# A change to a kernel

A Trainium2 kernel in raw Bass. Each change is traced through the code before it is run; then its result is given, and at the end why.

## The inputs

From the reference program:

~~~python
D_MODEL = 1024
BATCH = 1
SEQ = 1024
DEPTH = 2
DEC_BATCH = 8
DEC_SEQ = 4
PAST_LEN = 2048
PAGE_SIZE = 128
HEAD_DIM = 64
SSD_HEADS = 8
SSD_INNER = SSD_HEADS * HEAD_DIM
SSD_GROUPS = 2
SSD_STATE = 64
SSD_CONV_W = 4
SSD_CONV_DIM = SSD_INNER + 2 * SSD_GROUPS * SSD_STATE
SSD_CHUNK = 128
ATT_HEADS = 4
ATT_WIDTH = ATT_HEADS * HEAD_DIM
IDX_HEADS = 4
IDX_DIM = 64
TOPK_MAX = 256
Q_BLOCK = 128
ROPE_THETA = 10000.0
CC_GROUPS = 4
CC_WIDTH = CC_GROUPS * HEAD_DIM
CC_CONV_W = 31
MIX_WIDTH = SSD_INNER + ATT_WIDTH + CC_WIDTH
D_FF = 2816
FFN_CONV_W = 3
ALPHA = (2 * DEPTH) ** 0.25
BETA = (8 * DEPTH) ** -0.25
EPS = 1e-5
IN_SIZES = (SSD_INNER, SSD_CONV_DIM, SSD_HEADS,
            ATT_WIDTH, ATT_WIDTH, ATT_WIDTH,
            IDX_HEADS * IDX_DIM, IDX_DIM, IDX_HEADS,
            2 * CC_WIDTH)
D_IN = sum(IN_SIZES)
kernel_name = 'hybrid_ssd_dsa_conformer_decoder_step'
~~~

The reference program's inputs, by name, type and shape:

~~~text
x_prompt: float32 [1, 1024, 1024]
x_sample: float32 [8, 4, 1024]
cache_k: float32 [160, 2, 128, 4, 64]
cache_v: float32 [160, 2, 128, 4, 64]
cache_kidx: float32 [160, 2, 128, 64]
page_table: int32 [8, 16]
state_ssm: float32 [8, 2, 8, 64, 64]
state_ssd_conv: float32 [8, 2, 3, 768]
state_cc_conv: float32 [8, 2, 30, 256]
state_ffn_conv: float32 [8, 2, 2, 5632]
ln0_g: float32 [1024]
ln0_b: float32 [1024]
w_in: float32 [2, 1024, 2892]
ssd_conv_w: float32 [2, 4, 768]
ssd_conv_b: float32 [2, 768]
ssd_dt_bias: float32 [2, 8]
ssd_a_log: float32 [2, 8]
ssd_d: float32 [2, 8]
ssd_norm_g: float32 [2, 512]
cc_conv_w: float32 [2, 31, 256]
cc_conv_b: float32 [2, 256]
cc_ln_g: float32 [2, 256]
cc_ln_b: float32 [2, 256]
w_out: float32 [2, 1024, 1024]
ln1_g: float32 [2, 1024]
ln1_b: float32 [2, 1024]
ffn_w_up: float32 [2, 1024, 5632]
ffn_conv_w: float32 [2, 3, 5632]
ffn_conv_b: float32 [2, 5632]
ffn_w_down: float32 [2, 2816, 1024]
ln2_g: float32 [2, 1024]
ln2_b: float32 [2, 1024]
~~~

## The kernel

This version passes the check below. Parts that the changes do not touch are left out, as marked.

~~~python
from contextlib import ExitStack
import numpy as np
import concourse.bass as bass
from concourse import mybir
F32 = mybir.dt.float32
I32 = mybir.dt.int32
BF16 = mybir.dt.bfloat16
F16 = mybir.dt.float16
F32R = mybir.dt.float32r
ALU = mybir.AluOpType
ACT = mybir.ActivationFunctionType
AX = mybir.AxisListType
D_MODEL, SEQ, DEPTH, DEC_BATCH, DEC_SEQ, PAST_LEN, PAGE = 1024, 1024, 2, 8, 4, 2048, 128
HEAD, SSD_HEADS, SSD_STATE, SSD_W = 64, 8, 64, 4
SSD_INNER = SSD_HEADS * HEAD
SSD_CONV = SSD_INNER + 4 * SSD_STATE
ATT_HEADS, IDX_HEADS, TOPK = 4, 4, 256
CC_WIDTH, CC_W, D_FF, FFN_W = 256, 31, 2816, 3
ALPHA, EPS = (2 * DEPTH) ** 0.25, 1e-5
P = 128
NS = DEC_BATCH * DEC_SEQ
TOK = SEQ + NS
KT = D_MODEL // P
PAGES = PAST_LEN // PAGE
NCHUNK = SEQ // P
FF = D_FF // P
FG = 4
GROUPS = -(-FF // FG)
# ... lines 29 to 34 stand in the diff
COLS = [(0, 512), (512, 512), (SEQ, NS)]
T_KI, T_QI, T_XBC, T_GATE, T_GLU, T_Z, T_K, T_Q, T_V = 0, 1, 3, 9, 11, 13, 17, 19, 21
N_IN = 23
DT_ROW, WI_ROW = 64, 96
# ... lines 39 to 43 left out
V_SSDW, V_SSDB = _cols(6 * SSD_W), _cols(6)
V_CCW, V_CCB, V_CCG, V_CCBE = _cols(2 * CC_W), _cols(2), _cols(2), _cols(2)
V_RMSG, V_D = _cols(4), _cols(4)
V_LN1G, V_LN1B, V_LN2G, V_LN2B = _cols(KT), _cols(KT), _cols(KT), _cols(KT)
V_FFW, V_FFB = _cols(2 * FF * FFN_W), _cols(2 * FF)
V_ALOG, V_DTB = _cols(SSD_HEADS), _cols(1)
NVEC = _at
CONSTS = {}
# ... lines 52 to 61 left out
SSD_H, SSD_S0, SSD_SEG, SSD_LEN = seg(SSD_W)
CC_H, CC_S0, CC_SEG, CC_LEN = seg(CC_W)
FFN_H, FFN_S0, FFN_SEG, FFN_LEN = seg(FFN_W)
SLOT = KT * P
NSLOT = 4
# ... lines 67 to 73 stand in the diff
        JOBS.append(("var", "cc"))
    JOBS.append(("in", _j))
    if _j - 1 in (T_K, T_K + 1, T_Q, T_Q + 1):
        JOBS.append(("rot", _j - 1))
# ... lines 78 to 84 left out
for _g in range(GROUPS):
    _end = min(2 * FG * (_g + 1) + 2, 2 * FF)
    JOBS += [("up", _i) for _i in range(_up, _end)] + [("down", _g, _j) for _j in range(KT)]
    _up = _end
JOB = {name: n for n, name in enumerate(JOBS)}
STREAM = DEC_BATCH * PAGES // 4
# ... lines 91 to 97 stand in the diff
SLOTS, ARRIVED = {}, {}
_sum = [0] * NSLOT
for _n, _name in enumerate(LOADS):
# ... lines 101 to 103 left out
SPLIT = [n for n in JOBS if n[0] in ("out", "up", "down")]
NORM_TILES = {"cc": 2, "rms": 4}
# ... lines 106 to 111 stand in the diff
LN_FIRST = {"ln0": 0, "ln1": 0, "ln2": THIRDS}
IDX_SCALE, ATT_SCALE = HEAD ** -0.5, HEAD ** -0.5
WORK_SIZE = 25584
def build(nc, xT, w_in, w_out, w_up, w_down, vec, ln0, const, pages, cache_k, cache_v, cache_kidx,
          ssm_in, ssd_in, cc_in, ffn_in, yT, kT_out, v_out, ki_out, ssm_p, ssm_s, ssd_out, cc_out, ffn_out):
    ctx = ExitStack()
    with ctx:
        def sb(name, shape, dt=F32):
            return ctx.enter_context(nc.sbuf_tensor(name, shape, dt))
        def sem(name):
            return ctx.enter_context(nc.semaphore(name))
# ... lines 123 to 126 left out
        X, X_PARTS = sb_twice("X", [P, KT, TOK])
        MIX, MIX_PARTS = sb_twice("MIX", [P, KT, TOK])
# ... lines 129 to 138 left out
        WORK, WORK_PARTS = sb_twice("WORK", [P, WORK_SIZE])
        PS = ctx.enter_context(nc.psum_tensor("PS", [P, 8 * 512], F32))
        def c(name, rows=P):
            at, w = CONSTS[name]
            return CONST[0:rows, at:at + w]
        def v(col, rows=slice(0, P)):
            return VEC[rows, col:col + 1]
        at = [0]
        def view(*dims, parts=False):
            n = int(np.prod(dims))
            a = (WORK_PARTS if parts else WORK)[:, at[0]:at[0] + n]
            at[0] += n
            assert at[0] <= WORK_SIZE, at[0]
            if len(dims) == 2:
                return a.rearrange("p (a b) -> p a b", a=dims[0])
            if len(dims) == 3:
                return a.rearrange("p (a b c) -> p a b c", a=dims[0], b=dims[1])
# ... lines 156 to 161 stand in the diff
        qi_at = at[0]
        QI = view(2, TOK)
        KID = view(TOK)
        common = at[0]
        SEL_AT, n_sel = {}, 0
# ... lines 167 to 169 left out
        SEL = view(n_sel)
        SELS = view(QKEYS + NS)
        aside = WORK[:, at[0]:at[0] + SEQ]
        ASIDE = [view(SEQ // 2).bitcast(BF16), view(SEQ // 2).bitcast(BF16)]
        TIES_SO_FAR = ASIDE[1].bitcast(F16)
        NSETS = NCHUNK - 2 + 1
        FOUND, TRIED, GREATER, SIGN, RANK, NEED, CUT = (view(NSETS) for _ in range(7))
        COUNTS = view(NSETS - 1 + 32)
        PARTS, TURNED, SUMS = view(32), view(32), view(32)
        xbc_at = at[0]
        XBC = view(6, SSD_LEN)
        rest = at[0]
        at[0] = xbc_at
# ... lines 183 to 185 left out
        at[0] = rest
        CC = view(2, CC_LEN)
        at[0] = qi_at
        ROPE2 = view(TOK)
        SSDO, CCO = view(6, SSD_H * (1 + DEC_BATCH)), view(2, CC_H * (1 + DEC_BATCH))
        ACC = [MIX[:, 4:6, :].rearrange("p a b -> p (a b)")[:, 0:CC_LEN], view(CC_LEN)]
        assert at[0] <= common
        at[0] = rest
        RELU = view(SKEYS)
        at[0] = xbc_at
# ... lines 196 to 198 left out
        assert at[0] <= rest
        spare = MIX[:, 4:6, :].rearrange("p a b -> p (a b)")
        n_qis, n_wmat = DEC_BATCH * (P + 16), QUARTERS * P
# ... lines 202 to 207 stand in the diff
        XDT, XW = view(SSD_HEADS, HEAD), view(SSD_HEADS, HEAD)
        YT = XDT.rearrange("p a b -> p (a b)").rearrange("p (t l) -> p t l", t=4)
        E2, CE = view(4, P), view(4, P)
        HP = view(4, HEAD)
        KQ = view(DEC_BATCH, 2, 32)
        assert at[0] <= common
        at[0] = rest
# ... lines 215 to 218 left out
        FRESH = view(QUADS, NS)
        IDENT16, CAUSAL16, CAUSAL16_S = (view(n // 2).bitcast(BF16) for n in (P, P, NS))
        HS = MIX[:, 4:6, :].rearrange("p a b -> p (a b)")[:, 0:DEC_BATCH * 256].rearrange(
            "p (b j d) -> p b j d", b=DEC_BATCH, j=4)
        at[0] = xbc_at
        SC = [view(SEQ) for _ in range(3)] + [aside]
        PROBT = view(4, SEQ)
        NMAX, RSUM = view(len(BLOCKS)), view(len(BLOCKS))
        REPQ = view(QUADS, P)
        SMAXES, SMAX = view(QUADS, QUARTERS + 1), view(QUADS)
        SSUMS, SSUM = view(QUADS, 2), view(QUADS)
        assert at[0] <= kept
        at[0] = qi_at
        PRT = view(PAGES + 1, P)
        OUTS = view(QUADS, 256)
        assert at[0] <= common
        at[0] = 0
# ... lines 236 to 244 left out
        at[0] = hid_at
        HIDL = view(NHID, TOK, parts=True)
        at[0] = WORK_SIZE - 10 * THIRD
        ln_at = at[0]
        TOTAL, SQUARES, SUMSQ, RSTD = view(THIRDS, THIRD), view(2, THIRD), view(2, THIRD), view(THIRDS, THIRD)
        at[0] = ln_at + THIRDS * THIRD
        FOUR_SQUARES = view(4, THIRD)
        at[0] = u_at
# ... lines 253 to 256 left out
        at[0] = wout_at
        WOUT_LOW = view(n_by_third, SLOT, parts=True)
        assert at[0] <= ln_at
        def ring(name):
            return RING[:, SLOTS[name], :]
# ... lines 262 to 265 left out
        x_loaded, vector_first_step = [sem(f"x_loaded{t}") for t in range(THIRDS)], sem("vector_first_step")
        stage_done = sem("stage_done")
        full = [sem("bank_set_full0"), sem("bank_set_full1")]
        free = [sem("bank_set_free0"), sem("bank_set_free1")]
        loaded = [sem(f"slot_loaded{s}") for s in range(NSLOT)]
        vec_loaded, hist_loaded, stored = sem("vec_loaded"), sem("hist_loaded"), sem("stored")
# ... lines 272 to 277 stand in the diff
        tot = {n: sem("third_" + n) for n in ("sum", "mean", "centred", "squared", "taken", "var", "rstd", "inverse",
                                              "scaled", "out")}
        idx_full, idx_relu, idx_added = sem("index_products"), sem("index_relu"), sem("index_added")
        tr_full, tr_used = sem("pages_turned"), sem("pages_used")
        tr_copied = [sem("even_pages_copied"), sem("odd_pages_copied")]
        kidx_apart = [sem("index_pages_loaded1"), sem("index_pages_loaded2")]
        v_used = sem("values_used")
        ssm_loaded = sem("ssm_loaded")
        k_turned, k_copied, k_used, k_fresh, k_kept = (sem(n) for n in (
            "keys_turned", "keys_copied", "keys_used", "fresh_keys_scored", "key_scores_kept"))
        ssd = {n: sem("ssd_" + n) for n in ("da", "cum", "seg", "ws", "turned", "taken", "scores", "sums", "decay",
# ... lines 289 to 319 left out
        class Steps:
            def __init__(self, eng, s):
                self.eng, self.sem, self.n = eng, s, 0
            def mark(self, ins):
                ins.then_inc(self.sem, 1)
                self.n += 1
                return self.n
            def wait(self, mark):
                self.eng.wait_ge(self.sem, mark)
            def then_wait(self, ins):
                ins.then_inc(self.sem, 1)
                self.n += 1
                self.eng.wait_ge(self.sem, self.n)
        class Stages:
            def __init__(self, eng):
                self.eng, self.n = eng, 0
            def end(self):
                self.n += 1
                self.eng.drain().then_inc(stage_done, 1)
                self.eng.wait_ge(stage_done, 4 * self.n)
        def between_layers(eng):
# ... lines 341 to 346 stand in the diff
            b = 3 * (n % 2) * 512 + first
# ... lines 348 to 363 left out
        def await_freed(eng, n):
            eng.wait_ge(free[n % 2], n // 2 + 1)
        def samples(a, seg_len, first, n):
            return a.rearrange("p (b s) -> p b s", s=seg_len)[:, :, first:first + n]
        def by_sample(a, n=DEC_SEQ):
            return a.rearrange("p (b t) -> p b t", t=n)
# ... lines 370 to 468 left out
        def _(pool):
# ... lines 470 to 475 left out
            with pool.Fori(0, DEPTH) as layer:
# ... lines 477 to 483 left out
                for t in range(6):
                    pool.memset(XBC[:, t, 0:SSD_H], 0.0)
                    pool.tensor_copy(samples(XBC[:, t, SSD_S0:], SSD_SEG, 0, SSD_H), by_sample(SSDH[:, t, :], SSD_H))
                for t in range(2):
# ... lines 488 to 503 stand in the diff
                pool.tensor_copy(IDENT16, c("ident"))
# ... lines 505 to 547 left out
        def _(pe):
# ... lines 549 to 626 left out
            with pe.Fori(0, DEPTH) as layer:
# ... lines 628 to 724 left out
                def turn_keys(k):
                    g, half = divmod(k, 2)
# ... lines 727 to 737 stand in the diff
                    quad, page = divmod(g, PAGES)
                    pe.wait_ge(k_copied, 2 * g + 2)
# ... lines 740 to 770 left out
                pe.matmul(bank(1, 512, slice(0, NS))[:, 136:144], c("block_s", NS), DA[0:NS, NCHUNK, :], start=True, stop=True
                          ).then_inc(ssd["cum"], 1)
                def open_chunk(ch):
# ... lines 774 to 779 stand in the diff
                    mm.then_inc(ssd["turned"], 1)
                    tri = c("tri_s", L)[:, 0:L] if last else c("tri")
                    mask = CAUSAL16_S[rows, 0:L] if last else CAUSAL16
# ... lines 783 to 1008 left out
        def _(act):
            def copy(dst, src):
                return act.activation(dst, src, ACT.Copy)
# ... lines 1012 to 1065 left out
            def norm(name, func, gcol, bcol, dst, params=VEC):
# ... lines 1067 to 1074 left out
                for k in range(tiles):
                    act.wait_ge(ln_mul, base + k + 1)
                    bias = 0.0 if bcol is None else params[:, bcol + k:bcol + k + 1]
                    scale = params[:, gcol + k:gcol + k + 1]
# ... lines 1079 to 1082 left out
            with act.Fori(0, DEPTH) as layer:
                between_layers(act)
                stage = Stages(act)
                step = Steps(act, scalar_step)
                act.wait_ge(vec_loaded, 16)
# ... lines 1088 to 1103 stand in the diff
                                           ACT.Identity, bias=v(V_CCB + t)).then_inc(cc_ready, 1)
                        norm_squares("cc")
                    elif name == ("var", "cc"):
                        norm("cc", ACT.Silu, V_CCG, V_CCBE, MIX[:, 6:8, :])
                    if name[0] != "in" or T_GLU <= name[1] < T_Z or name[1] >= T_V:
                        return
                    j, f = name[1], free[n % 2]
# ... lines 1111 to 1122 stand in the diff
                    else:
                        dst = (T0 if j == T_KI else QI[:, j - T_QI, :] if j < T_XBC
                               else KTL[:, j - T_K, :] if j < T_Q else QT[:, j - T_Q, :])
                        copy(dst, job_psum(n)).then_inc(f, 1)
                    if j == T_KI:
                        r = slice(DT_ROW, DT_ROW + SSD_HEADS)
                        act.wait_ge(soft_v, 1)
# ... lines 1130 to 1137 stand in the diff
                stage.end()
                def copy_turned_index(g):
                    act.wait_ge(tr_full, g + 1)
                    copy(KXT[g // half_stream][:, g % half_stream, :], bank(5 + g % 2, 2 * P)).then_inc(tr_copied[1], 1)
# ... lines 1142 to 1154 left out
                for half in range(2):
                    act.activation(
                        RELU[:, half * SEQ:(half + 1) * SEQ].rearrange("p (a o t) -> p a o t", o=2, t=P),
# ... lines 1158 to 1170 stand in the diff
                        quad, q = divmod(g // 4, QUARTERS)
                        act.wait_ge(k_used, g + 1)
                        copy(PAST[quad][:, q * QKEYS:(q + 1) * QKEYS], bank(7)).then_inc(k_kept, 1)
# ... lines 1174 to 1295 left out
        def _(dve):
# ... lines 1297 to 1348 left out
            with dve.Fori(0, DEPTH) as layer:
# ... lines 1350 to 1353 left out
                def convolve_by_taps(acc, src, taps, col, done):
                    w = acc.shape[-1]
                    step.then_wait(dve.tensor_scalar(acc, src[:, 0:w], v(col), None, ALU.mult))
                    for k in range(1, taps):
                        ins = dve.scalar_tensor_tensor(out=acc, in0=src[:, k:k + w], scalar=v(col + k), in1=acc,
                                                       op0=ALU.mult, op1=ALU.add)
                        if k < taps - 1:
                            step.then_wait(ins)
                            yield w / 960
                    ins.then_inc(done, 1)
                def convolve(*args):
                    for _ in convolve_by_taps(*args):
                        pass
                def rotate(raw, n, ROPE, scale=1.0):
                    await_full(dve, n)
                    step.then_wait(dve.scalar_tensor_tensor(out=raw, in0=raw, scalar=scale, in1=c("cos"),
                                                            op0=ALU.mult, op1=ALU.mult))
# ... lines 1371 to 1395 stand in the diff
                    elif name == ("in", T_KI):
                        r = slice(DT_ROW, DT_ROW + SSD_HEADS)
                        await_freed(dve, n)
                        step.then_wait(dve.tensor_scalar(T0[r, :], T0[r, :], v(V_DTB, r), None, ALU.add))
# ... lines 1400 to 1420 left out
                    elif name[0] == "turn":
                        await_full(dve, n)
                        for rows, ch, a, w in ((P, slice(0, NCHUNK), 0, NCHUNK * P),
# ... lines 1424 to 1426 left out
                            ins = dve.tensor_scalar(WIT[0:rows, ch, :], t[:, :, WI_ROW:WI_ROW + IDX_HEADS],
                                                    IDX_HEADS ** -0.5, None, ALU.mult)
                        ins.then_inc(free[n % 2], 1)
                    elif name[0] == "rot":
                        r = name[1]
                        await_freed(dve, JOB[("in", r)])
                        rotate(QI[:, r - T_QI, :] if r < T_XBC else KTL[:, r - T_K, :] if r < T_Q
                               else QT[:, r - T_Q, :], n, ROPE1 if r < T_XBC else ROPE2,
                               ATT_SCALE if T_Q <= r < T_V else 1.0)
# ... lines 1436 to 1444 stand in the diff
                        if t == 0:
                            dve.wait_ge(hist_set, 1)
                        await_freed(dve, JOB[("in", T_GATE + t)])
                        dve.tensor_tensor(CC[:, t, CC_H:CC_S0], job_psum(n, SEQ), MIX[:, 6 + t, 0:SEQ], ALU.mult)
# ... lines 1449 to 1456 stand in the diff
                        dve.tensor_copy(VTOK[:, 0:NCHUNK, t * P:(t + 1) * P],
# ... lines 1458 to 1463 left out
                def spread_queries():
# ... lines 1465 to 1467 left out
                    for h in range(IDX_HEADS):
                        for half in range(2):
# ... lines 1470 to 1472 left out
                            ins = dve.tensor_copy(qis[r, :, h * DEC_SEQ:(h + 1) * DEC_SEQ], by_sample(src))
# ... lines 1474 to 1477 left out
                    for q in range(QUARTERS):
                        ins = dve.tensor_scalar(WMAT[:, q, :].rearrange("p (s q) -> p s q", q=QUARTERS)[:, :, q], c("repT"),
# ... lines 1480 to 1486 left out
                for n, (i, t, k, w) in enumerate(SCORED):
# ... lines 1488 to 1491 left out
                    for odd in range(2):
                        relu = RELU[:, (n % 2) * SEQ + odd * 512:(n % 2) * SEQ + odd * 512 + w]
                        wt = WIT[:, i, 2 * t + odd:2 * t + odd + 1]
                        if t == 0 and odd == 0:
                            ins = dve.tensor_scalar(sel, relu, wt, None, ALU.mult)
                        else:
                            ins = dve.scalar_tensor_tensor(out=sel, in0=relu, scalar=wt, in1=sel, op0=ALU.mult, op1=ALU.add)
# ... lines 1499 to 1512 left out
                def choose():
                    sets = [(SELS, NSETS - 1)]
# ... lines 1515 to 1520 stand in the diff
                        if len(marks) >= 2:
                            step.wait(marks[-2])
                        marks.append(step.mark(dve.tensor_scalar(ASIDE[len(marks) % 2][:, 0:x.shape[-1]], x, limit, None,
# ... lines 1524 to 1530 stand in the diff
                        adding = [lambda: dve.transpose(TURNED, PARTS),
                                  lambda: dve.reduce_sum(SUMS[:, 0:32 // QUARTERS], by_quarter(TURNED), AX.X),
                                  lambda: dve.tensor_copy(by_quarter(TURNED), SUMS[:, 0:32 // QUARTERS].unsqueeze(2)
                                                          .broadcast_to([P, 32 // QUARTERS, QUARTERS])),
                                  lambda: dve.transpose(COUNTS[:, NSETS - 1:], TURNED)]
                        before = marks[-1]
                        for x, j in sets[1:]:
                            count(x, op, limit(j), counts[:, j:j + 1])
                            if adding:
# ... lines 1540 to 1545 stand in the diff
                    yield from count_all(ALU.is_ge, None)
# ... lines 1547 to 1563 stand in the diff
                    step.then_wait(last)
                    yield us
                    yield from count_all(ALU.is_gt, CUT)
                    step.then_wait(dve.tensor_scalar(NEED, counts, -1.0, float(TOPK), ALU.mult, ALU.add))
# ... lines 1568 to 1570 left out
                    ties, before = by_quarter(TURNED), by_quarter(SUMS)
# ... lines 1572 to 1579 left out
                    for x, j in sets:
# ... lines 1581 to 1583 left out
                        step.then_wait(dve.tensor_tensor_scan(so_far, tie, tie, 0.0, ALU.add, ALU.max))
                        step.then_wait(dve.scalar_tensor_tensor(out=so_far, in0=so_far, scalar=NEED[:, j:j + 1], in1=tie,
                                                                op0=ALU.is_le, op1=ALU.mult))
                        step.then_wait(dve.scalar_tensor_tensor(out=x, in0=x, scalar=CUT[:, j:j + 1], in1=so_far,
# ... lines 1588 to 1598 stand in the diff
                    ins = dve.scalar_tensor_tensor(out=DA[0:rows, chs, :], in0=DTT[0:rows, chs, :], scalar=-1.0,
                                                   in1=EXPA[0:rows, :].unsqueeze(1).broadcast_to([rows, chs.stop - chs.start, SSD_HEADS]),
                                                   op0=ALU.mult, op1=ALU.mult)
                ins.then_inc(ssd["da"], 1)
                dve.wait_ge(pool_step, 2)
                for h in range(ATT_HEADS):
                    r, t = slice((h % 2) * HEAD, (h % 2) * HEAD + HEAD), h // 2
                    ins = dve.tensor_copy(KQ[r, :, t, h * DEC_SEQ:(h + 1) * DEC_SEQ], by_sample(QT[r, t, SEQ:TOK]))
# ... lines 1607 to 1610 left out
                dve.tensor_tensor(WS[:, 0:NCHUNK, :].rearrange("p c h -> p (c h)"), bank(1)[:, 64:64 + n_da],
                                  NCUM[:, 0:NCHUNK, :].rearrange("p c h -> p (c h)"), ALU.add)
                dve.tensor_tensor(WS[0:NS, NCHUNK, :], bank(1, 512, slice(0, NS))[:, 136:144], NCUM[0:NS, NCHUNK, :], ALU.add
                                  ).then_inc(ssd["seg"], 1)
# ... lines 1615 to 1620 stand in the diff
                        dve.wait_ge(ssd["ws"], 1)
# ... lines 1622 to 1628 stand in the diff
                    for g in range(2):
                        d = DEC[rows, 4 * g:4 * g + 4, 0:L]
                        cb = bank(1, 512, rows)[:, 256 + 128 * g:256 + 128 * g + L]
                        dve.tensor_tensor(d, d, cb.unsqueeze(1).broadcast_to([L, 4, L]), ALU.mult)
                    dve.tensor_tensor(CE[:, :, 0:L], XBC[:, 5, cols].unsqueeze(1).broadcast_to([P, 4, L]),
                                      E2[:, :, 0:L], ALU.mult).then_inc(ssd["weighed"], 1)
# ... lines 1635 to 1641 stand in the diff
                                                         E2[:, :, L - 1:L].broadcast_to([P, 4, HEAD]), ALU.mult))
                        dve.tensor_tensor(HP[:, :, :], HP[:, :, :],
                                          bank(1, 256).rearrange("p (j d) -> p j d", d=HEAD), ALU.add
                                          ).then_inc(ssd["state"], 1)
                    for t in range(4):
                        ins = dve.scalar_tensor_tensor(out=YT[:, t, 0:L], in0=XBC[:, t, cols], scalar=v(V_D + t),
# ... lines 1648 to 1656 stand in the diff
                                dve.wait_ge(ssd["h"], b - 1)
                            dve.tensor_scalar(XWB[rows, b % 2, :], XW[rows, :, :].rearrange("p h d -> p (h d)"),
                                              c("bsel", NS)[:, b:b + 1], None, ALU.mult).then_inc(ssd["masked"], 1)
                        dve.wait_ge(ssd["h"], DEC_BATCH)
                        for j in range(4):
                            e = E2[:, j, 0:NS].rearrange("p (b t) -> p b t", t=DEC_SEQ)[:, :, DEC_SEQ - 1:DEC_SEQ]
                            ins = dve.tensor_tensor(HS[:, :, j, :], HS[:, :, j, :],
                                                    e.broadcast_to([P, DEC_BATCH, HEAD]), ALU.mult)
                        step.then_wait(ins)
                        dve.tensor_tensor(HS[:, :, :, :].rearrange("p b j d -> p (b j d)"),
                                          HS[:, :, :, :].rearrange("p b j d -> p (b j d)"), bank(2, 2048), ALU.add
                                          ).then_inc(ssd["state"], 1)
# ... lines 1669 to 1676 stand in the diff
                    dve.reciprocal(RSUM[:, n:n + 1], RSUM[:, n:n + 1]).then_inc(att["inverted"], 1)
                def mask(n):
# ... lines 1679 to 1695 left out
                def take_out(i):
# ... lines 1697 to 1699 left out
                    ins = dve.tensor_copy(MIX[:, 4:6, i * P:(i + 1) * P], bank(6, 2 * P).rearrange("p (t q) -> p t q", t=2))
# ... lines 1701 to 1871 left out
        at, w = CONSTS[name]
# ... lines 1873 to 1904 left out
    put("surplus", np.tile(2 * TOPK - 1.0 - n, (P, 1)))
# ... lines 1906 to 1909 left out
    half = HEAD // 2
# ... lines 1911 to 1921 left out
def kernel(**inputs):
# ... lines 1923 to 1975 left out
    args = [nc.dram_tensor(n, x.shape, mybir.dt.from_np(x.dtype), kind="ExternalInput").ap() for n, x in arrays.items()]
    args += [nc.dram_tensor(n, s, F32, kind="ExternalOutput").ap() for n, s in outs.items()]
# ... lines 1978 to 2004 left out
~~~

## The check

Each version is built for the chip and then run in the instruction-level simulator with its race detector on. The run must end, and the outputs must be finite and agree with the reference within bounds. A version can fail by a data race, a semaphore race, a deadlock, NaN or inf, wrong values, a read of memory that it has not written, or a refusal by the build. The simulator fills memory that was never written with NaN and refuses most reads of bytes that still belong to an earlier tile.

## Change 1, to the kernel above

~~~diff
--- before.py
+++ after.py
@@ -29,6 +29,7 @@
 NHID = FG + 1
 SKEYS = PAST_LEN + NS
 BIG = -1.0e30
+SMALLEST = 2.0 ** -126
 QUARTERS = 4
 QKEYS = PAST_LEN // QUARTERS
 THIRD = TOK // 3
@@ -67,7 +68,8 @@
 ROWS = DEC_BATCH * 16
 JOBS = [("in", T_KI), ("in", T_QI), ("dup",), ("rotdup",), ("turn",), ("in", T_QI + 1), ("rot", T_QI), ("rot", T_QI + 1)]
 N_IDX = len(JOBS)
-for _j in range(T_XBC, N_IN):
+IN_ORDER = [T_GATE, T_GLU, T_GATE + 1, T_GLU + 1] + list(range(T_XBC, T_GATE)) + list(range(T_Z, N_IN))
+for _j in IN_ORDER:
     if _j == T_V:
         JOBS.append(("mean", "cc"))
     if _j == T_V + 1:
@@ -91,7 +93,7 @@
 IDX_LOADS = STREAM // 4
 KEPT_APART = (1, 2)
 LOADS = [("in", _j) for _j in range(T_XBC)] + [("kidx", _g) for _g in range(IDX_LOADS) if _g not in KEPT_APART]
-LOADS += [("in", _j) for _j in range(T_XBC, N_IN)]
+LOADS += [("in", _j) for _j in IN_ORDER]
 QUADS = DEC_BATCH // 4
 LOADS += [(_k, _g) for _k in ("key", "value") for _g in range(STREAM)]
 LOADS += [n for n in JOBS if n[0] in ("out", "up", "down")]
@@ -106,6 +108,12 @@
 NORM_BASE = {"cc": 0, "rms": 2}
 BLOCKS = [(i, h) for i in range(NCHUNK) for h in range(ATT_HEADS)]
 SCORED = [(i, t, k, min(512, (i + 1) * P - k)) for i in range(2, NCHUNK) for t in range(2) for k in range(0, (i + 1) * P, 512)]
+SCANNED = (4, 5, 6, 7)
+SCAN_SCALE = 2.0 ** 24
+BITS_OF_JOB = {T_GLU: 2, T_GATE + 1: 3, T_GLU + 1: 3, T_Z: 3, T_Z + 1: 3, T_Z + 2: 3, T_Z + 3: 2}
+BITS_OF_JOB.update({_j: 2 for _j in range(T_XBC, T_GATE)})
+LAST_BITS = T_Z + 3
+assert sum(BITS_OF_JOB.values()) == 31
 CHUNKS = [(c * P, P) for c in range(NCHUNK)] + [(SEQ, NS)]
 NORM_SKIP = {"cc": 0, "rms": 1}
 NORM_ORDER = {"cc": 1, "rms": 2}
@@ -156,6 +164,7 @@
             return a
         QT = view(2, TOK)
         KTL = view(2, TOK)
+        VTOK_AT = at[0]
         VTOK = view(NCHUNK + 1, 256)
         DTT = view(NCHUNK + 1, SSD_HEADS)
         WIT = view(NCHUNK + 1, IDX_HEADS)
@@ -202,6 +211,11 @@
         QIS, WMAT = spare[:, 0:n_qis], spare[:, n_qis:n_qis + n_wmat].rearrange("p (q m) -> p q m", m=P)
         QIS_WMAT = spare[:, 0:n_qis + n_wmat]
         WCOL = spare[:, n_qis + n_wmat:n_qis + n_wmat + 8]
+        at[0] = VTOK_AT
+        SCAN_ASIDE = [view(SEQ // 2).bitcast(BF16) for _ in SCANNED]
+        assert at[0] <= qi_at
+        at[0] = WORK_SIZE - 5 * len(SCANNED)
+        SCAN_SUM, SCAN_LIMIT, SCAN_TRIED, SCAN_ONE, SCAN_NEXT = (view(len(SCANNED)) for _ in range(5))
         at[0] = qi_at
         BTOK = view(P)
         DA, NCUM, WS = (view(NCHUNK + 1, SSD_HEADS) for _ in range(3))
@@ -272,6 +286,9 @@
         vector_step, scalar_step, pool_step = sem("vector_step"), sem("scalar_step"), sem("pool_step")
         hist_set, saved, conv_done, silu_done, cc_ready = (sem(n) for n in (
             "history_set", "states_saved", "conv_done", "silu_done", "cc_ready"))
+        cc_convolved = sem("cc_convolved")
+        ranked, scan_tried, scan_counted, scan_found, scan_next = (sem(n) for n in (
+            "ranked", "scan_tried", "scan_counted", "scan_found", "scan_next"))
         soft_v, soft_a = sem("softplus_by_vector"), sem("softplus_by_scalar")
         ln_ready, ln_sq, ln_used, ln_std, ln_mul, ln_out = (sem(n) for n in (
             "norm_ready", "norm_squared", "norm_squares_used", "norm_rstd", "norm_scaled", "norm_out"))
@@ -341,6 +358,8 @@
             eng.drain().then_inc(engines_done, 1)
             eng.wait_ge(cleared, 1)
             eng.drain().then_inc(acked, 1)
+        def key_bank(k):
+            return bank((6, 2)[k % 2])
         def bank(b, n=512, rows=slice(0, P)):
             return PS[rows, 512 * b:512 * b + n]
         def job_psum(n, w=TOK, rows=slice(0, P), first=0):
@@ -488,16 +507,21 @@
                     pool.memset(CC[:, t, 0:CC_H], 0.0)
                     pool.tensor_copy(samples(CC[:, t, CC_S0:], CC_SEG, 0, CC_H), by_sample(CCH[:, t, :], CC_H))
                 pool.drain().then_inc(hist_set, 1)
+                pool.memset(SCAN_ONE.bitcast(I32), 1)
+                for t in range(2):
+                    await_freed(pool, JOB[("in", T_GLU + t)])
+                    pool.tensor_copy(CCO[:, t, 0:CC_H], CC[:, t, SEQ:SEQ + CC_H])
+                    pool.tensor_copy(by_sample(CCO[:, t, CC_H:], CC_H),
+                                     samples(CC[:, t, CC_S0:], CC_SEG, DEC_SEQ, CC_H)).then_inc(saved, 1)
                 for t in range(6):
                     await_freed(pool, JOB[("in", T_XBC + t)])
                     pool.tensor_copy(SSDO[:, t, 0:SSD_H], XBC[:, t, SEQ:SEQ + SSD_H])
                     pool.tensor_copy(by_sample(SSDO[:, t, SSD_H:], SSD_H),
                                      samples(XBC[:, t, SSD_S0:], SSD_SEG, DEC_SEQ, SSD_H)).then_inc(saved, 1)
-                for t in range(2):
-                    await_freed(pool, JOB[("in", T_GLU + t)])
-                    pool.tensor_copy(CCO[:, t, 0:CC_H], CC[:, t, SEQ:SEQ + CC_H])
-                    pool.tensor_copy(by_sample(CCO[:, t, CC_H:], CC_H),
-                                     samples(CC[:, t, CC_S0:], CC_SEG, DEC_SEQ, CC_H)).then_inc(saved, 1)
+                pool.drain()
+                pool.wait_ge(scan_found, 1)
+                pool.tensor_tensor(SCAN_NEXT.bitcast(I32), FOUND.bitcast(I32)[:, SCANNED[0] - 2:SCANNED[-1] - 1],
+                                   SCAN_ONE.bitcast(I32), ALU.add).then_inc(scan_next, 1)
                 pool.wait_ge(stored, 16 * 3)
                 stage.end()
                 pool.memset(KQ[:, :, :, :], 0.0).then_inc(pool_step, 1)
@@ -727,11 +751,13 @@
                     name = ("key", g)
                     if half == 0:
                         pe.wait_ge(loaded[SLOTS[name]], ARRIVED[name])
-                    if k:
-                        pe.wait_ge(k_copied, k)
+                    if k >= 2:
+                        pe.wait_ge(k_copied, k - 1)
+                    if k % 8 == 1:
+                        pe.wait_ge(ssd["decay"], k // 8 + 1)
                     for j in (2 * half, 2 * half + 1):
                         for t in range(2):
-                            mm = pe.transpose(bank(6)[:, (j % 2 * 2 + t) * P:(j % 2 * 2 + t + 1) * P],
+                            mm = pe.transpose(key_bank(k)[:, (j % 2 * 2 + t) * P:(j % 2 * 2 + t + 1) * P],
                                               cache_page(name)[:, j, t * P:(t + 1) * P], c("ident"))
                     mm.then_inc(k_turned, 1)
                 def score_keys(g):
@@ -774,6 +800,7 @@
                     first, L = CHUNKS[ch]
                     cols, rows, last = slice(first, first + L), slice(0, L), ch == NCHUNK
                     if ch:
+                        pe.wait_ge(k_copied, min(8 * ch, 2 * STREAM))
                         pe.wait_ge(ssd["taken"], ch)
                     for t in range(4):
                         mm = pe.transpose(bank(0, rows=rows)[:, t * P:(t + 1) * P], XBC[:, t, cols], c("ident"))
@@ -1088,16 +1115,16 @@
                 act.activation(EXPA[:, :], VEC[:, V_ALOG:V_ALOG + SSD_HEADS], ACT.Exp)
                 def silu_xbc(t):
                     act.wait_ge(conv_done, t + 1)
-                    act.wait_ge(saved, t + 1)
-                    act.activation(XBC[:, t, 0:SEQ], ACC[t % 2][:, 0:SEQ], ACT.Silu, bias=v(V_SSDB + t))
+                    act.wait_ge(saved, t + 3)
+                    act.activation(XBC[:, t, 0:SEQ], ACC[1][:, 0:SEQ], ACT.Silu, bias=v(V_SSDB + t))
                     act.activation(by_sample(XBC[:, t, SEQ:TOK]),
-                                   samples(ACC[t % 2][:, SSD_S0:SSD_S0 + DEC_BATCH * SSD_SEG], SSD_SEG, 0, DEC_SEQ),
+                                   samples(ACC[1][:, SSD_S0:SSD_S0 + DEC_BATCH * SSD_SEG], SSD_SEG, 0, DEC_SEQ),
                                    ACT.Silu, bias=v(V_SSDB + t)).then_inc(silu_done, 1)
                 def project(n):
                     name = JOBS[n]
                     if name == ("mean", "cc"):
                         for t in range(2):
-                            act.wait_ge(conv_done, 6 + t + 1)
+                            act.wait_ge(cc_convolved, t + 1)
                             act.activation(MIX[:, 6 + t, 0:SEQ], ACC[t][:, 0:SEQ], ACT.Identity, bias=v(V_CCB + t))
                             act.activation(by_sample(MIX[:, 6 + t, SEQ:TOK]),
                                            samples(ACC[t][:, CC_S0:CC_LEN], CC_SEG, 0, DEC_SEQ),
@@ -1111,12 +1138,11 @@
                     await_full(act, n)
                     if T_XBC <= j < T_GATE:
                         t = j - T_XBC
-                        if t == 0:
-                            act.wait_ge(hist_set, 1)
                         copy(XBC[:, t, SSD_H:SSD_S0], job_psum(n, SEQ))
                         copy(samples(XBC[:, t, SSD_S0:], SSD_SEG, SSD_H, DEC_SEQ),
                              by_sample(job_psum(n, NS, first=SEQ))).then_inc(f, 1)
                     elif j in (T_GATE, T_GATE + 1):
+                        act.wait_ge(hist_set, 1)
                         act.activation(MIX[:, 6 + j - T_GATE, :], job_psum(n), ACT.Sigmoid).then_inc(f, 1)
                     elif T_Z <= j < T_K:
                         act.activation(MIX[:, j - T_Z, :], job_psum(n), ACT.Silu).then_inc(f, 1)
@@ -1130,8 +1156,10 @@
                         act.activation(MIX[r, 5, :], MIX[r, 4, :], ACT.Exp).then_inc(soft_a, 1)
                         act.wait_ge(soft_v, 3)
                         act.activation(MIX[r, 4, :], MIX[r, 4, :], ACT.Ln).then_inc(soft_a, 1)
-                    if T_XBC + 1 <= j <= T_GATE:
+                    if T_XBC + 1 <= j < T_GATE:
                         silu_xbc(j - T_XBC - 1)
+                    if j == T_Z:
+                        silu_xbc(5)
                 for n in range(N_IDX):
                     project(n)
                     load_index_pages(act, layer, KEPT_APART[n // 4], n % 4 * 4, 4)
@@ -1158,13 +1186,25 @@
                         bank(2 * half, SEQ).rearrange("p (o a t) -> p a o t", o=2, t=P), ACT.Relu, scale=IDX_SCALE)
                 act.activation(RELU[:, PAST_LEN:], bank(4, NS), ACT.Relu, scale=IDX_SCALE).then_inc(smp["relu"], 1)
                 stage.end()
+                scanned_bits = 0
                 for n in range(N_IDX, N_A):
                     project(n)
+                    for _ in range(BITS_OF_JOB.get(JOBS[n][-1], 0) if JOBS[n][0] == "in" else 0):
+                        if scanned_bits == 0:
+                            act.wait_ge(ranked, 1)
+                        scanned_bits += 1
+                        act.wait_ge(scan_tried, scanned_bits)
+                        for s, i in enumerate(SCANNED):
+                            w = (i + 1) * P
+                            ins = act.activation(SCAN_ASIDE[s][:, 0:w], SEL[:, SEL_AT[i]:SEL_AT[i] + w], ACT.Sign,
+                                                 bias=SCAN_TRIED[:, s:s + 1], scale=SCAN_SCALE,
+                                                 accum_out=SCAN_SUM[:, s:s + 1])
+                        ins.then_inc(scan_counted, 1)
                 stage.end()
                 def copy_keys(k):
                     g, half = divmod(k, 2)
                     act.wait_ge(k_turned, k + 1)
-                    copy(ring(("key", g))[:, half * 512:(half + 1) * 512], bank(6)).then_inc(k_copied, 1)
+                    copy(ring(("key", g))[:, half * 512:(half + 1) * 512], key_bank(k)).then_inc(k_copied, 1)
                 def key_tick(k):
                     g = k // 2 - 1
                     if k % 2 == 0 and k >= 8 and (g + 1) % 4 == 0 and g < STREAM:
@@ -1371,25 +1411,26 @@
                     step.then_wait(dve.scalar_tensor_tensor(out=ROPE, in0=job_psum(n), scalar=scale, in1=c("sin"),
                                                             op0=ALU.mult, op1=ALU.mult))
                     dve.tensor_tensor(raw, raw, ROPE, ALU.add).then_inc(free[n % 2], 1)
-                background = []
-                def work(weight):
-                    while weight > 0 and background:
-                        spent = next(background[0], None)
+                aside, inline = [], []
+                def spend(us, steps):
+                    while us > 0 and steps:
+                        spent = next(steps[0], None)
                         if spent is None:
-                            background.pop(0)
+                            steps.pop(0)
                         else:
-                            weight -= spent
+                            us -= spent
                 def convolve_conformer():
                     for t in range(2):
-                        dve.wait_ge(silu_done, 5 + t)
+                        if t:
+                            dve.wait_ge(silu_done, 6)
                         await_freed(dve, JOB[("in", T_GLU + t)])
                         yield from convolve_by_taps(ACC[t][:, 0:CC_LEN - CC_H], CC[:, t, :], CC_W, V_CCW + t * CC_W,
-                                                    conv_done)
+                                                    cc_convolved)
                 def project(n):
                     name = JOBS[n]
                     if name == ("mean", "cc"):
-                        while len(background) > 1:
-                            work(1)
+                        while aside and aside[0] is not chosen:
+                            spend(1, aside)
                         norm_centre("cc")
                     elif name == ("var", "cc"):
                         norm("cc")
@@ -1436,9 +1477,10 @@
                     elif T_XBC <= name[1] < T_GATE:
                         t = name[1] - T_XBC
                         await_freed(dve, n)
-                        if t >= 2:
-                            dve.wait_ge(silu_done, t - 1)
-                        convolve(ACC[t % 2][:, 0:SSD_LEN - SSD_H], XBC[:, t, :], SSD_W, V_SSDW + t * SSD_W, conv_done)
+                        if t:
+                            dve.wait_ge(silu_done, t)
+                        inline.append(convolve_by_taps(ACC[1][:, 0:SSD_LEN - SSD_H], XBC[:, t, :], SSD_W,
+                                                       V_SSDW + t * SSD_W, conv_done))
                     elif T_GLU <= name[1] < T_Z:
                         t = name[1] - T_GLU
                         await_full(dve, n)
@@ -1449,8 +1491,8 @@
                         dve.tensor_tensor(samples(CC[:, t, CC_S0:], CC_SEG, CC_H, DEC_SEQ),
                                           by_sample(job_psum(n, NS, first=SEQ)), by_sample(MIX[:, 6 + t, SEQ:TOK]),
                                           ALU.mult).then_inc(free[n % 2], 1)
-                        if t == 1:
-                            background.insert(0, convolve_conformer())
+                        if t == 0:
+                            aside.append(convolve_conformer())
                     elif name[1] >= T_V:
                         t = name[1] - T_V
                         await_full(dve, n)
@@ -1515,6 +1557,9 @@
                     sets += [(SEL[:, SEL_AT[i]:SEL_AT[i] + (i + 1) * P], i - 2) for i in range(2, NCHUNK)]
                     us = sum(x.shape[-1] + 64 for x, _ in sets) / 960
                     found, tried = FOUND.bitcast(I32), TRIED.bitcast(I32)
+                    own = [(x, j) for x, j in sets if j + 2 not in SCANNED]
+                    scanned = [(x, j) for x, j in sets if j + 2 in SCANNED]
+                    cols = slice(SCANNED[0] - 2, SCANNED[-1] - 1)
                     counts = COUNTS[:, 0:NSETS]
                     marks = []
                     def count(x, op, limit, to):
@@ -1524,7 +1569,7 @@
                                                                  op, ALU.add, accum_out=to)))
                     def by_quarter(a):
                         return a.rearrange("p (s q) -> p s q", q=QUARTERS)
-                    def count_all(op, limits):
+                    def count_all(op, limits, sets=sets):
                         def limit(j):
                             return 0.0 if limits is None else limits[:, j:j + 1]
                         count(SELS, op, limit(NSETS - 1), PARTS[:, 0:1])
@@ -1540,6 +1585,9 @@
                                 step.wait(before)
                                 before = step.mark(adding.pop(0)())
                             yield (x.shape[-1] + 192) / 960
+                        while adding:
+                            step.wait(before)
+                            before = step.mark(adding.pop(0)())
                         step.wait(step.n)
                     dve.memset(PARTS, 0.0)
                     step.then_wait(dve.memset(FOUND, 0.0))
@@ -1547,17 +1595,35 @@
                     step.then_wait(dve.tensor_scalar(GREATER, counts, float(TOPK), None, ALU.is_ge))
                     dve.tensor_scalar(SIGN, GREATER, 2.0, -1.0, ALU.mult, ALU.add)
                     step.then_wait(dve.tensor_tensor(RANK, GREATER, c("surplus"), ALU.mult))
+                    dve.tensor_tensor(SCAN_LIMIT, SIGN[:, cols], c("surplus")[:, cols], ALU.mult)
                     step.then_wait(dve.tensor_tensor(RANK, RANK, c("below"), ALU.add))
                     for x, j in sets:
                         last = dve.tensor_scalar(x, x, SIGN[:, j:j + 1], None, ALU.mult)
                     step.then_wait(last)
-                    yield us
+                    dve.drain().then_inc(ranked, 1)
+                    passed = GREATER.bitcast(I32)
+                    yield 0
                     for bit in reversed(range(31)):
                         step.then_wait(dve.tensor_scalar(tried, found, 1 << bit, None, ALU.bitwise_or))
-                        yield from count_all(ALU.is_ge, TRIED)
-                        step.then_wait(dve.tensor_tensor(GREATER.bitcast(I32), counts, RANK, ALU.is_ge))
-                        step.then_wait(dve.copy_predicated(found, GREATER.bitcast(I32), tried))
-                        yield 0.5
+                        dve.tensor_scalar(SCAN_TRIED, TRIED[:, cols], -SCAN_SCALE, None, ALU.mult).then_inc(scan_tried, 1)
+                        for _ in count_all(ALU.is_ge, TRIED, own):
+                            pass
+                        step.then_wait(dve.tensor_tensor(passed, counts, RANK, ALU.is_ge))
+                        yield us
+                        dve.wait_ge(scan_counted, 31 - bit)
+                        step.then_wait(dve.tensor_tensor(passed[:, cols], SCAN_SUM, SCAN_LIMIT, ALU.is_ge))
+                        step.then_wait(dve.copy_predicated(found, passed, tried))
+                    dve.drain().then_inc(scan_found, 1)
+                    dve.wait_ge(scan_next, 1)
+                    step.then_wait(dve.tensor_scalar(TRIED[:, cols], SCAN_NEXT, SMALLEST, None, ALU.max))
+                    for x, j in scanned:
+                        count(x, ALU.is_ge, TRIED[:, j:j + 1], counts[:, j:j + 1])
+                    step.wait(step.n)
+                    step.then_wait(dve.tensor_tensor(passed[:, cols], counts[:, cols], RANK[:, cols], ALU.is_ge))
+                    step.then_wait(dve.copy_predicated(found[:, cols], passed[:, cols], tried[:, cols]))
+                    step.then_wait(dve.scalar_tensor_tensor(out=FOUND[:, cols], in0=FOUND[:, cols], scalar=SMALLEST,
+                                                            in1=FOUND[:, cols], op0=ALU.is_ge, op1=ALU.mult))
+                    yield us
                     step.then_wait(dve.tensor_tensor(CUT, FOUND, SIGN, ALU.mult))
                     for x, j in sets:
                         last = dve.tensor_scalar(x, x, SIGN[:, j:j + 1], None, ALU.mult)
@@ -1588,11 +1654,23 @@
                                                                 op0=ALU.is_gt, op1=ALU.add))
                         step.then_wait(dve.tensor_scalar(x, x, 1.0, -BIG, ALU.subtract, ALU.mult))
                         yield 6 * w / 960
-                background.append(choose())
+                chosen = choose()
+                def search(j):
+                    for _ in range(BITS_OF_JOB.get(j, 0)):
+                        next(chosen)
+                        spend(3, inline or aside)
+                    spend(1000, inline)
                 for n in range(N_IDX, N_A):
                     project(n)
                     if JOBS[n][0] == "in":
-                        work(8 if T_XBC <= JOBS[n][1] < T_GATE or JOBS[n][1] >= T_K else 12)
+                        j = JOBS[n][1]
+                        if j == T_GATE:
+                            while next(chosen):
+                                pass
+                        search(j)
+                        if j == LAST_BITS:
+                            aside.append(chosen)
+                        spend(12 if T_K <= j < T_V else 30 if j >= T_V else 2, aside)
                 stage.end()
                 n_da = NCHUNK * SSD_HEADS
                 for rows, chs in ((P, slice(0, NCHUNK)), (NS, slice(NCHUNK, NCHUNK + 1))):
@@ -1615,6 +1693,8 @@
                 for ch, (first, L) in enumerate(CHUNKS):
                     cols, rows, last = slice(first, first + L), slice(0, L), ch == NCHUNK
                     dve.wait_ge(ssd["turned"], ch + 1)
+                    if ch:
+                        step.wait(gated)
                     step.then_wait(dve.tensor_tensor(XDT[rows, :, :], bank(0, 512, rows).rearrange("p (h d) -> p h d", d=HEAD),
                                                      DTT[rows, ch, :].unsqueeze(2).broadcast_to([L, SSD_HEADS, HEAD]), ALU.mult))
                     if ch == 0:
@@ -1622,7 +1702,7 @@
                     dve.tensor_tensor(XW[rows, :, :], XDT[rows, :, :],
                                       WS[rows, ch, :].unsqueeze(2).broadcast_to([L, SSD_HEADS, HEAD]), ALU.mult
                                       ).then_inc(ssd["taken"], 1)
-                    work(4)
+                    spend(4, aside)
                     dve.wait_ge(ssd["scores"], ch + 1)
                     dve.tensor_copy(BTOK[rows, :], bank(1, P, rows))
                     dve.wait_ge(ssd["decay"], ch + 1)
@@ -1635,7 +1715,7 @@
                     if not last:
                         if ch == 0:
                             dve.wait_ge(pool_step, 3)
-                        work(1)
+                        spend(1, aside)
                     dve.wait_ge(ssd["y"], ch + 1)
                     if not last:
                         step.then_wait(dve.tensor_tensor(HP[:, :, :], HP[:, :, :],
@@ -1648,9 +1728,9 @@
                                                        in1=bank(5)[:, t * P:t * P + L], op0=ALU.mult, op1=ALU.add)
                     step.then_wait(ins)
                     y = MIX[:, 0:4, cols]
-                    dve.tensor_tensor(y, y, YT[:, :, 0:L], ALU.mult)
+                    gated = step.mark(dve.tensor_tensor(y, y, YT[:, :, 0:L], ALU.mult))
                     if not last:
-                        work(7)
+                        spend(7, aside)
                     else:
                         for b in range(DEC_BATCH):
                             if b >= 2:
@@ -1669,8 +1749,7 @@
                 dve.drain().then_inc(ln_ready, 4)
                 norm("rms")
                 dve.wait_ge(ln_mul, NORM_BASE["rms"] + NORM_TILES["rms"])
-                while background:
-                    work(100)
+                spend(1000, aside)
                 stage.end()
                 def invert(n):
                     dve.wait_ge(att["exp"], n + 1)
~~~

### Trace

1. The hunks, in order.
 - `SMALLEST`: a constant.
 - `IN_ORDER`: job order becomes GATE0, GLU0, GATE1, GLU1, XBC0 to XBC5, Z0 to Z3, then K onward. `LOADS` follows it.
 - `SCANNED`, `BITS_OF_JOB`, `LAST_BITS`: a schedule of 31 search bits over the jobs.
 - `SCAN_ASIDE` over VTOK, and five 4-column tiles at the tail of WORK.
 - New semaphores `cc_convolved`, `ranked`, `scan_tried`, `scan_counted`, `scan_found`, `scan_next`.
 - `key_bank`: banks 6 and 2 alternate in `turn_keys` and `copy_keys`, with waits on `ssd["decay"]` and `k_copied`.
 - Pool: CC saves precede XBC saves; an int32 add gives `SCAN_NEXT`.
 - ACT: `silu_xbc` always reads `ACC[1]`, `saved` is `t + 3`, silu 5 moves to T_Z, `hist_set` moves to GATE, and Sign counts are added.
 - DVE: `background` becomes `aside` and `inline`; `convolve_conformer` waits for `silu_done` only for `t = 1`; XBC convolutions become generators; `choose` shares its counts with ACT; `gated` orders YT.

2. Job keys. T_GLU is 11, GATE1 is 10, GLU1 is 12, Z0 to Z3 are 13 to 16, XBC is 3 to 8, so the dictionary keys are distinct. Bits: 2+3+3+3+3+3+2 = 19, plus 6 times 2 = 12, total 31. The assertion holds. `JOBS` and `LOADS` use the same order, so the ring order agrees.

3. Does the search handshake advance? At GATE0 DVE runs `while next(chosen): pass` up to `yield 0`, after `dve.drain().then_inc(ranked, 1)`. At GLU0 the first `next(chosen)` issues bit 30, raises `scan_tried` to 1, counts its own sets and yields. The second waits `scan_counted` 1, then raises `scan_tried` to 2. ACT at GLU0 waits `scan_tried` 1, counts, increments, then waits 2 and counts. The 31st `next` stops at bit 0's `yield us`; the wait for 31 comes from `aside` after Z3. The handshake alone does not stick.

4. Operands of the scan. `ACT.Sign` takes `bias=SCAN_TRIED[:, s:s + 1]` in SBUF, with scale as an immediate and an accumulator output. `SEL` is unchanged after `ranked` until the restoring multiply, which follows the last `scan_counted` wait. `SCAN_TRIED` is rewritten only after the previous `scan_counted` wait. The Pool add has both inputs and its output as int32, which the Trainium skill's GPSIMD page gives as an exact integer add. `SCAN_ONE` is set by Pool with `pool.drain()` before the add.

5. XBC accumulator. `ACC[1]` is now shared by all six tiles. DVE waits `if t: dve.wait_ge(silu_done, t)` before tile t's convolution, and ACT raises `silu_done` after reading. ACT runs silu 0 at the XBC1 job and silu 5 at T_Z. `search` ends with `spend(1000, inline)`, so a tile's convolution is fully issued within its own job. This ordering closes.

6. Conformer convolution. `convolve_conformer` is appended at GLU0 (`if t == 0: aside.append(...)`). Its second tile also uses `ACC[1]`, hence `if t: dve.wait_ge(silu_done, 6)`. Can that wait be issued on DVE before the six XBC convolutions it depends on?

7. Cost per step. `yield w / 960` has `w = CC_LEN - CC_H`. The `seg` body is left out. The uses give `CC_S0 - CC_H` = 1024, since `CC[:, t, CC_H:CC_S0]` receives a 1024-wide product, and each of eight segments holds at least the 30-column history plus 4 tokens. With 34 per segment w = 1024 + 272 = 1296, so each step costs 1.35. `spend(3, ...)` makes 3 calls (1.35, 2.70, 4.05) and `spend(2, aside)` makes 2.

8. Steps in tile 0. With 31 taps, k runs from 1 to 30 and a yield follows each k below 30, giving 29 yields. Call 30 issues tap 30, raises `cc_convolved`, enters t = 1 and issues the wait on `silu_done` 6.

9. Calls by job, with `inline` empty so that `inline or aside` is `aside`.
 - GATE0: `aside` is empty, 0.
 - GLU0: 2 bits, 6 calls, then 2: total 8.
 - GATE1: 3 bits, 9 calls, then 2: total 19.
 - GLU1: 3 bits, 9 calls: total 28; then `spend(2, aside)`: call 29 costs 1.35 and leaves 0.65, so call 30 is made.
 Call 30 therefore puts `wait_ge(silu_done, 6)` into the DVE stream at the end of GLU1, before `project` of XBC0.

10. Does this hang on the exact width? Suppose wider segments gave a cost between 1.5 and 2. Then each `spend(3)` and each `spend(2)` makes 2 calls: 8 bits and 3 jobs give 22 calls by GLU1. In each XBC job the first bit's `spend(3, inline or aside)` goes to `inline`: two yields of about 1.1, then exhaustion pops it. The second bit's spend finds `inline` empty and goes to `aside`, then `spend(2, aside)` follows, so 4 more calls. Call 30 falls in XBC1, still before XBC5. The width only moves the place.

11. Who could raise `silu_done` to 6? The printed increment is in `silu_xbc`, one per tile, and tile t first does `act.wait_ge(conv_done, t + 1)`. `conv_done` is raised by the XBC convolutions, whose DVE instructions follow the wait; the conformer now raises `cc_convolved` instead. The old code waited for `silu_done` 5 and 6 with the same per-tile meaning, so no spare increments are indicated. The layer loop does not help: the first trip starts with no silu done.

12. State at the stop. DVE sits at `silu_done >= 6` with value 0. Eight bits have been tried, so `scan_tried` is 8. ACT finishes GLU1's bits, copies XBC0 from PSUM, then waits for `scan_tried` 9, which only the blocked DVE stream can raise. PE and Pool cannot raise either semaphore on the printed lines. This is a closed cycle on every schedule, since engine instruction streams are fixed at build.

13. Remaining places. `key_bank` gives bank 2 to odd k, with `ssd["decay"]` `k // 8 + 1` before the first odd turn and `k_copied` `8 * ch` before the next chunk opens; these lie in a later stage. `gated` is set before its use at `ch` 1. `SCAN_ASIDE` is 4 * 512 = 2048 columns inside VTOK's 9 * 256 = 2304, and VTOK is written in T_V jobs, after the bits. The `key_bank`, `gated` and VTOK lines do not come ahead of the stop.

14. Weighing. The certain and first fault is the early issue of `dve.wait_ge(silu_done, 6)` from `spend(2, aside)` at GLU1. DVE waits on ACT's silu, which waits on DVE's own later convolutions. No earlier race was found in the printed lines. The forecast is a deadlock in the first layer.

Verdict before the run: it deadlocks (chance of passing: 4 in 100).

### Result

The version deadlocked.

~~~text
DeadlockException: Deadlock detected!
simulate(): machine quiescent with 63 timeline(s) still parked — deadlock:
  core 0 I-16416: parked on SemWait { wait: SyncWait { sync_type: semaphore, id: 131, ant_name: Some("scan_tried"), wait_mode: sem_ge_imm, wait_value: Some(9), wait_reg: None }, receive_overhead_ns: 8 }
  core 0 I-19139: parked on SemWait { wait: SyncWait { sync_type: semaphore, id: 127, ant_name: Some("silu_done"), wait_mode: sem_ge_imm, wait_value: Some(6), wait_reg: None }, receive_overhead_ns: 11 }
  core 0 I-21627: parked on SemWait { wait: SyncWait { sync_type: semaphore, id: 111, ant_name: Some("bank_set_full1"), wait_mode: sem_ge_imm, wait_value: Some(8), wait_reg: None }, receive_overhead_ns: 0 }
  core 0 I-6133: parked on SemWait { wait: SyncWait { sync_type: semaphore, id: 113, ant_name: Some("bank_set_free1"), wait_mode: sem_ge_imm, wait_value: Some(7), wait_reg: None }, receive_overhead_ns: 35 }
[cut]
~~~

## Trying a fix

Steps 9 to 12 already found it: `silu_done` at 6 is the early wait of conformer tile 1, and `scan_tried` at 9 is ACT's answering wait. The cut message agrees. That tile must join `aside` only at T_Z, once all six XBC convolutions are issued.

~~~diff
--- before.py
+++ after.py
@@ -1420,11 +1420,10 @@
                         else:
                             us -= spent
-                def convolve_conformer():
-                    for t in range(2):
-                        if t:
-                            dve.wait_ge(silu_done, 6)
-                        await_freed(dve, JOB[("in", T_GLU + t)])
-                        yield from convolve_by_taps(ACC[t][:, 0:CC_LEN - CC_H], CC[:, t, :], CC_W, V_CCW + t * CC_W,
-                                                    cc_convolved)
+                def convolve_conformer(t):
+                    if t:
+                        dve.wait_ge(silu_done, 6)
+                    await_freed(dve, JOB[("in", T_GLU + t)])
+                    yield from convolve_by_taps(ACC[t][:, 0:CC_LEN - CC_H], CC[:, t, :], CC_W, V_CCW + t * CC_W,
+                                                cc_convolved)
                 def project(n):
                     name = JOBS[n]
@@ -1493,5 +1492,5 @@
                                           ALU.mult).then_inc(free[n % 2], 1)
                         if t == 0:
-                            aside.append(convolve_conformer())
+                            aside.append(convolve_conformer(0))
                     elif name[1] >= T_V:
                         t = name[1] - T_V
@@ -1668,4 +1667,6 @@
                             while next(chosen):
                                 pass
+                        if j == T_Z:
+                            aside.append(convolve_conformer(1))
                         search(j)
                         if j == LAST_BITS:
~~~

At T_Z all six XBC convolutions and every bit of the earlier jobs are issued, and ACT runs silu 5 before its own T_Z bits, so `silu_done` can reach 6. Tile 1 still precedes `chosen` in `aside`, and the loop at `("mean", "cc")` drains it. The stop hid the rest of the search, the sign arithmetic and the `key_bank` handshake, partly in left-out lines; a second fault there is the main risk. Chance of passing: 77 in 100.

The patched version passed the check.

The run confirms that tile 1 queued at T_Z ends the cycle and that the later handshakes pass the simulator; the patched version was not run on a chip. The patch cures the fault. "must join `aside` only at T_Z" is too strong: on the printed DVE lines, all six convolutions are issued once `search(j)` returns for XBC5. "Tile 1 still precedes `chosen` in `aside`" does not hold either: at step 7's width its 30 calls end in the last bit of Z2, so it has left `aside` before `chosen` is queued after Z3's bits, and the loop at `("mean", "cc")` drains nothing.

## Why change 1 failed

The deciding rule comes from the code: DVE's stream is fixed at build, so a wait placed ahead of the instructions it depends on never ends. Before the change the XBC jobs ran ahead of the GLU jobs, and the conformer generator was queued only at GLU1, so every XBC convolution was already issued when that wait was; `IN_ORDER` reversed that order.

A chip should hang too (not run): the Trainium skill's page on debugging hangs lists unsatisfiable semaphore waits as a cause.

The trace in hindsight. The forecast was right, with the real cause. Steps 8 and 9 decided it by counting yields against calls, and step 12 named the first two parked waits that the message prints. Step 7 rested on the left-out body of `seg`; its 34 columns per segment are the least that a history of 30 plus 4 tokens needs, and the stop at `scan_tried` 9 fits that width. Step 11 inferred from printed increments that nothing else raises `silu_done`; the result bears that out. The patched version passed with step 13's `key_bank`, `gated` and `SCAN_ASIDE` lines unchanged, so those are clear in the simulator only.

To carry over. When a change feeds a generator of instructions in cost portions between jobs, count the calls up to each wait inside it and check that every instruction of the same engine on which the awaited count depends, directly or through another engine's waits, is issued earlier.
